# A change to a kernel

A Trainium2 kernel in raw Bass. Each change is traced through the code before it is run; then its result is given, and at the end why.

## The inputs

From the reference program:

~~~python
D_MODEL = 1024
BATCH = 1
SEQ = 512
DEPTH = 1
PLE_DIM = 256
D_MIX = D_MODEL
CONV_WIDTH = D_MIX // 2
CONV_HEADS = 8
POOL_WIDTH = D_MIX - CONV_WIDTH
POOL_WINDOWS = (2, 4, 8, 16)
POOL_GROUP = POOL_WIDTH // len(POOL_WINDOWS)
IN_PROJ_WIDTH = 3 * CONV_WIDTH + POOL_WIDTH
CONV_K = 3
PEER_HEADS = 8
PEER_QDIM = 256
PEER_HALF = PEER_QDIM // 2
N_KEYS = 128
N_EXPERTS = N_KEYS * N_KEYS
PEER_TOPK = 16
TOKEN_BLOCK = 128
EPS = 1e-6
DEPTH_2 = 2
CTX_LEN = 256
GRID_W = 64
N_MIXERS = 3
ROPE_BASE = 10000.0
BLOCK = 128
A_HEADS = 16
A_KV_HEADS = 4
A_GROUP = A_HEADS // A_KV_HEADS
A_HEAD_DIM = D_MODEL // A_HEADS
A_WIDTH = A_HEADS * A_HEAD_DIM
A_KV_WIDTH = A_KV_HEADS * A_HEAD_DIM
A_IN = 2 * A_WIDTH + 2 * A_KV_WIDTH
WINDOW = 128
B_HEADS = 16
B_NOPE = 64
B_ROPE = 32
B_V = 64
B_Q_LORA = D_MODEL // 2
B_KV_LORA = D_MODEL // 4
B_WIDTH = B_HEADS * B_V
B_IN = B_Q_LORA + B_KV_LORA + B_ROPE + B_WIDTH
C_INNER = 2 * D_MODEL
C_HEAD_DIM = 64
C_HEADS = C_INNER // C_HEAD_DIM
def setup_inputs(seed=0):
    out = dict(first_inputs(seed))
    for name, value in second_inputs(seed + 1).items():
        if name != "x":
            out[name + "_2"] = value
    return out
def setup_inputs(seed=0):
    import zlib
    import numpy as np
    out = dict(_drawn_inputs(seed))
    spreads = {}
    factors = {'g_ple': 7.696,
     'ctx_2': 3.675,
     'ada_b_2': 7.697,
     'norm_g_2': 8.0,
     'a_sink_2': 8.0,
     'b_q_norm_2': 8.0,
     'b_w_uq_2': 3.58,
     'b_kv_norm_2': 8.0}
    for name, (base, spread) in spreads.items():
        noise = np.random.default_rng([zlib.crc32(name.encode()), seed]).standard_normal(out[name].shape)
        drawn = base * np.exp(spread * noise) if base else spread * noise
        out[name] = __import__('jax').numpy.asarray(drawn.astype(out[name].dtype))
    for name, factor in factors.items():
        out[name] = (out[name] * factor).astype(out[name].dtype)
    return out
~~~

## The kernel

This version passes the check below. Parts that the changes do not touch are left out, as marked.

~~~python
import math
from collections import Counter
import numpy as np
import concourse.bass as bass
from concourse import mybir
from concourse.alu_op_type import AluOpType as ALU
F32 = mybir.dt.float32
F32R = mybir.dt.float32r
U32 = mybir.dt.uint32
AF = mybir.ActivationFunctionType
AX = mybir.AxisListType
P = 128
T = 512
NT = T // P
C = 256
TC = T + C
D = 1024
KC = D // P
EPS = 1e-6
POOL_WINDOWS = (2, 4, 8, 16)
PAD = max(POOL_WINDOWS) // 2
HEADS, TOPK, KEYS = 8, 16, 128
ENTRIES = HEADS * TOPK
RING = 4
JOBS = 2 * NT
JOB_UNIT = [0, 8, 17, 29, 41, 53, 65, 77, 88]
UNDER_ROUTER = JOB_UNIT[-1]
LAST_UPS = 8
HID_RING, DOWN_RING, ROW_RING, ADA_RING = 4, 3, 4, 2
PICKED = P
N = T - PICKED
GROUP = 8
# ... lines 33 to 37 left out
QUAD = 4
QUADS = N // QUAD
A_SCALE = 64 ** -0.5
B_SCALE = 96 ** -0.5
# ... lines 42 to 49 stand in the diff
def columns(parts):
    at, out = 0, {}
    for name, n in parts.items():
        out[name] = (at, n)
        at += n
    return out, at
VEC, N_VEC = columns(VECTORS)
CON, N_CON = columns(CONSTANTS)
FIRST, N_UNITS = columns(UNITS)
def unit(name, n=0):
    return FIRST[name][0] + n
# ... lines 61 to 66 stand in the diff
        return [1, 2]
    if unit("up", i) < THREE_UNTIL - 1:
        return [i + 2]
    return [i + 1] if unit("up", i) >= THREE_UNTIL else []
def up_bank(i):
    return 4 + i % 2 if i <= UNDER_ROUTER else 4 + i % 4
W_IN = [12, 13, 14, 15, 4, 8, 5, 9, 6, 10, 7, 11, 0, 1, 2, 3]
# ... lines 74 to 89 stand in the diff
    def __init__(self, nc, known):
        self.nc, self.known = nc, known
        self.sems, self.count, self.value = {}, Counter(), {}
    def sem(self, name):
# ... lines 94 to 96 left out
    def tick(self, name, key, by=1):
        assert (name, key) not in self.value, (name, key)
        self.count[name] += by
        self.value[name, key] = self.count[name]
        return self.sem(name), by
    def at(self, name, key):
        value = self.known[name, key] if self.known else 1
        return self.sem(name), value
def write(nc, d, known):
    s = Signals(nc, known)
    tick, at = s.tick, s.at
    nc.alloc_sbuf_tensor("fence", [P, 92 * T], F32)
    arena = nc.alloc_sbuf_tensor_at("arena", [P, 92 * T], F32, offset=SBUF_AT)
    def area(first, *shape):
        flat = arena[:, first * T:first * T + math.prod(shape)]
# ... lines 112 to 116 left out
    def columns_at(first, n):
        return arena[:, first:first + n]
    def rounded(name, first, *shape):
        return nc.alloc_sbuf_tensor_at(name, [P, *shape], F32R, offset=SBUF_AT + int(first * T * 4))[
            tuple(slice(None) for _ in range(len(shape) + 1))]
    slots = [area(2 * i, KC, P) for i in range(RING)]
    h = area(16, KC, T)
    xn = area(24, KC, T)
    xh, xl = rounded("x_high", 48, KC, T), rounded("x_low", 56, KC, T)
# ... lines 126 to 133 stand in the diff
    eps = nc.alloc_sbuf_tensor("eps", [P, 2], F32)
    first_of = nc.alloc_sbuf_tensor("first_of_quadrant", [P, 4], F32)[:, :]
    ada = nc.alloc_sbuf_tensor("ada", [P, 2, 3, KC, 2], F32)
    rstd = nc.alloc_sbuf_tensor("rstd", [P, T], F32)
    squares = [nc.alloc_sbuf_tensor(f"square{i}", [P, T], F32) for i in range(SQUARE_RING)]
    gathered = nc.alloc_sbuf_tensor("gathered", [P, T], F32)[:, :]
    fin_gain = nc.alloc_sbuf_tensor("fin_gain", [P, KC], F32)
    small = nc.alloc_sbuf_tensor("small", [P, 16, 8], F32)
    psum = nc.alloc_psum_tensor("psum", [P, 8 * T], F32)
    bank = [psum[:, b * T:(b + 1) * T] for b in range(8)]
    x_turned = psum[:, 6 * T:8 * T]
    def V(name, col=0):
        first = VEC[name][0] + col
        return vec[:, first:first + 1]
    def K(name, rows=slice(0, P)):
        first, n = CON[name]
        return con[rows, first:first + n]
    z, up = area(32, 4, T), area(36, 4, T + 2 * PAD)
# ... lines 152 to 154 left out
    mix = area(24, KC, T)
# ... lines 156 to 188 left out
    ctx, hc = area(32, KC, C), area(36, KC, C)
# ... lines 190 to 205 left out
    cq_h = [rounded(f"cq{c}_high", first, T) for c, first in enumerate((25, 47, 75, 90))]
    cq_l = rounded("cq_low", 40, 4, T)
    ckv_h, ckv_l = rounded("ckv_high", 87, 2, TC), rounded("ckv_low", 84, 2, TC)
    kr = area(72, 2, TC)
    kh_h = [rounded("keys0_high", 32, 2, TC), rounded("keys1_high", 35, 2, TC)]
    kh_l = [rounded("keys0_low", 72, 2, TC), rounded("keys1_low", 26, 2, TC)]
    qh_h = [rounded("queries0_high", 38, 2, T), rounded("queries1_high", 30, 2, T)]
    qh_l = [rounded("queries0_low", 8, 2, T), rounded("queries1_low", 62, 2, T)]
    q_rot = [area(70, T), area(71, T)]
    wv, vp = area(26, 2, D), area(48, TC // P, D)
# ... lines 216 to 221 stand in the diff
    wq_h, wq_l = (w[:, 0:1024].rearrange("p (k n) -> p k n", n=256) for w in (pair_h, pair_l))
    wk_h, wk_l = (w[:, 1024:1280].rearrange("p (k n) -> p k n", n=128) for w in (pair_h, pair_l))
    W_PIECES = (slice(0, 640), slice(640, 1280))
    FIRST_BANKS = (7, 6, 4, 5)
    b_prob = [columns_at(44 * T, TC), columns_at(44 * T + TC, TC), columns_at(60 * T, TC)]
    b_probt = [[area(first + 3 * half, TC // P, 2 * P) for half in range(2)] for first in (64, 10)]
    rope_rows = (slice(64, P), slice(0, 64))
    plain_rows = (slice(0, 64), slice(64, P))
# ... lines 230 to 250 stand in the diff
        if name == "a_x":
            return fin_gain[:, c:c + 1]
        layer, j = "ab".index(name[0]), int(name.endswith("ctx"))
        return ada[:, layer, 1, c, j:j + 1]
    def shift_of(name, c):
        if name in ("mix", "ffn", "ple"):
            return None
        layer, j = "ab".index(name[0]), int(name.endswith("ctx"))
        return ada[:, layer, 0, c, j:j + 1]
    def norm_parts(name):
        return (ch, cl) if name.endswith("ctx") else (xh, xl)
    A_JOBS, B_JOBS = 16 * (TC // P), 16 * NT
# ... lines 263 to 266 left out
    def b_job(j):
        pair, rest = divmod(j, 2 * NT)
        return pair, rest % 2, rest // 2
    B_BANKS = [6, 7, 1, 5, 0, 4, 3, 2]
# ... lines 271 to 276 stand in the diff
    for name, n in [("w_in", n) for n in range(16)] + [("w_o", n) for n in range(8)] + [
            ("w_q", n // 3 * 2 + n % 3 // 2) for n in range(24)]:
        ADA_AT.setdefault(unit(name, n), []).append(len([j for js in ADA_AT.values() for j in js]))
    def taken(n):
# ... lines 281 to 288 left out
    ROW_STEPS = [("job", j) for j in range(JOBS)] + [("up", n) for n in range(1, KEYS - UNDER_ROUTER)] + [
        ("down", e) for e in range(KEYS)]
# ... lines 291 to 319 left out
    def tensor(PE):
        PE.wait_ge(*at("filled", "eps"))
        def sum_up(name, what, start, stop):
# ... lines 323 to 325 left out
            part = width // 4
# ... lines 327 to 335 left out
        def gathered_sums(name):
            chunks, width, _ = NORMS[name]
            PE.wait_ge(*at("gathered", (name, chunks - 2)))
            sum_up(name, sums[name][:, 0:width], True, False)
            PE.wait_ge(*at("squared", (name, chunks - 1)))
            sum_up(name, square(name, chunks - 1), False, True).then_inc(*tick("norm_sum", (name, chunks - 1)))
        def spread(name):
            part = NORMS[name][1] // 4
            if name == "mix":
                PE.wait_ge(*at("filled", "first"))
            PE.wait_ge(*at("rstd", name))
            for g in range(4):
                last = PE.matmul(bank[SPREAD[name]][:, g * part:(g + 1) * part], first_of[:, g:g + 1].to_broadcast([P, P]),
                                 inverse[name][:, 0:part], start=True, stop=True)
            last.then_inc(*tick("spread", name))
        def chunk(u, b, k, parts, start, stop):
            w = BUFFER[u]
            if parts is not None:
                PE.wait_ge(*at("low", (parts, k)))
# ... lines 355 to 359 left out
        def on_x_pair(u, banks, parts):
            PE.wait_ge(*at("weights", u))
# ... lines 362 to 368 left out
        def dense(u, b, rh, rl, n, m, parts, ks, done, order=range(KC)):
# ... lines 370 to 385 left out
        def on_x(u, b, m=P, parts=None, order=range(KC)):
            PE.wait_ge(*low_done(u))
            dense(u, b, xh, xl, T, m, parts, KC, ("unit", u), order)
# ... lines 389 to 438 left out
        for half in range(2):
# ... lines 440 to 599 left out
        def a_scores(j):
# ... lines 601 to 614 left out
            if t < NT:
                first = tiles[0]
# ... lines 617 to 694 left out
        for piece in range(2, 8):
# ... lines 696 to 746 left out
        PE.wait_ge(*at("low", ("wv", 1)))
        PE.wait_ge(*at("low", ("b_ckv_x", 1)))
        PE.wait_ge(*at("low", ("b_ckv_ctx", 1)))
        for n in range(2 * (TC // P)):
# ... lines 751 to 755 left out
            out, tokens, features = bank[B_BANKS[n % 8]], slice(t * P, (t + 1) * P), slice(half * T, (half + 1) * T)
# ... lines 757 to 761 left out
        def project(pair, step):
            b = FIRST_BANKS[step] if pair == 0 else 7
            if step < 2:
# ... lines 765 to 770 left out
                elif step == 0:
                    PE.wait_ge(*at("w_low", (pair, 1)))
                    PE.wait_ge(*at("q_turned", (pair - 1, 1)))
                    PE.wait_ge(*at("q_low", (pair - 1, 1)))
# ... lines 775 to 784 left out
            if pair == 0 and i == 0:
                PE.wait_ge(*at("low", ("b_cq", 3)))
# ... lines 787 to 791 left out
            else:
                PE.wait_ge(*at("q_turned", (pair, 0)))
                PE.wait_ge(*at("q_low", (pair, 0)))
# ... lines 795 to 799 left out
        def b_scores(j):
            pair, half, t = b_job(j)
            p, rows = pair % 2, slice(t * P, (t + 1) * P)
            if j >= 2:
                PE.wait_ge(*at("exped", ("b", j - 2)))
# ... lines 805 to 807 left out
            if t == 0:
                PE.wait_ge(*at("q_low", (pair, half)))
# ... lines 810 to 813 left out
            for cols in (slice(0, T), slice(T, TC)):
# ... lines 815 to 818 left out
        def b_weigh(pair, two, piece):
            if piece == 0:
                PE.wait_ge(*at("prob_t", ("b", 8 * pair + 4 * two + 3)))
                if pair and two == 0:
                    PE.wait_ge(*at("b_gated", pair - 1))
            for half in range(2):
                head = 2 * pair + half
                last = PE.matmul(bank[6][64 * half:64 * half + 64, two * 2 * P:(two + 1) * 2 * P],
                                 vp[:, piece, head * 64:(head + 1) * 64], b_probt[two][half][:, piece, :],
# ... lines 828 to 833 stand in the diff
        b_scores(1)
        PE.wait_ge(*at("q_turned", (0, 1)))
        PE.wait_ge(*at("q_low", (0, 1)))
        for j in range(B_JOBS):
            pair, half, t = b_job(j)
            turn("b", j, b_prob, TC // P)
            if j + 2 < B_JOBS:
# ... lines 841 to 863 stand in the diff
            if u >= N_UNITS:
                return
            ACT.wait_ge(*at(f"slot{u % RING}_loaded", u))
            if BEFORE[u] is not None:
                ACT.wait_ge(*at("unit", BEFORE[u]))
            ACT.activation(wh[BUFFER[u]], slots[u % RING], AF.Copy).then_inc(*tick("weights_high", u))
        def square_chunk(name, c):
            at_ring = SQUARES.index((name, c))
            if at_ring >= SQUARE_RING:
                ACT.wait_ge(*at(*square_read(*SQUARES[at_ring - SQUARE_RING])))
            scale = {"a_x": V("g_final", c), "final": EPS ** 0.5}.get(name, 1.0)
            ACT.activation(square(name, c), norm_src[name][:, c, :], AF.Square, scale=scale).then_inc(
                *tick("squared", (name, c)))
        def root(name):
            chunks, width, b = NORMS[name]
            ACT.wait_ge(*at("norm_sum", (name, chunks - 1)))
            bias = eps[:, 1:2] if name == "a_x" else eps[:, 0:1]
            scale = 1.0 / (EPS * chunks * P) if name == "final" else 1.0 / (chunks * P)
            if name in SPREAD:
                width //= 4
            ACT.activation(inverse[name][:, 0:width], bank[b][:, 0:width], AF.Sqrt, bias=bias, scale=scale).then_inc(
                *tick("rooted", name))
        def highs(name):
            for c in range(NORMS[name][0]):
                high = norm_parts(name)[0][:, c, :]
                ACT.wait_ge(*at("normed", (name, c)))
                if shift_of(name, c) is None:
                    ACT.activation(high, normed_at(name, c), AF.Copy).then_inc(*tick("high", (name, c)))
                else:
                    ACT.activation(high, normed_at(name, c), AF.Identity, bias=shift_of(name, c)).then_inc(
# ... lines 894 to 896 left out
        def high_part(name, k, src, high):
            ACT.activation(high, src, AF.Copy).then_inc(*tick("high", (name, k)))
# ... lines 899 to 907 left out
        for n in range(16):
# ... lines 909 to 914 left out
            if n % 2 == 0 and n < 12:
                ACT.wait_ge(*at("unit", u))
                ACT.activation(up[:, n, PAD:PAD + T] if n < 4 else z[:, (n - 4) // 2, :], bank[n % 4], AF.Copy).then_inc(
                    *tick(*taken(n)))
            if n % 2 == 0 and 6 <= n <= 12:
                c = (n - 6) // 2
                ACT.wait_ge(*at("z", c))
                ACT.activation(mix[:, c, :], z[:, c, :], AF.Copy, scale=V("conv_w", 4 + c)).then_inc(*tick("conv0", c))
        for g in range(4):
            ACT.wait_ge(*at("pool_sum", g))
            ACT.activation(mix[:, 4 + g, :], bank[4 + g], AF.Copy, scale=V("pool_scale", g)).then_inc(
# ... lines 926 to 975 left out
        for half in range(2):
# ... lines 977 to 982 left out
        def gelu_rows(step):
            for g in GELU_AT.get(step, []):
                part = row_act[:, g * GROUP:(g + 1) * GROUP]
# ... lines 986 to 1121 left out
        def a_turn(j):
# ... lines 1123 to 1131 left out
            if near:
                first = tiles[0] * 2 * P + (t + 1) * P
# ... lines 1134 to 1193 left out
        for n in range(4):
# ... lines 1195 to 1197 left out
            ACT.activation(cq[:, n, :], bank[B_BANKS[n]], AF.Copy).then_inc(*tick("cq", n))
# ... lines 1199 to 1206 left out
        for n in range(KC):
# ... lines 1208 to 1215 left out
            ACT.activation(b_go[:, n, :], bank[B_BANKS[n]], AF.Silu).then_inc(*tick("b_silu", n))
            if n == 0:
                ACT.wait_ge(*at("cq", 3))
                square_chunk("b_cq", 3)
                ACT.wait_ge(*at("normed", ("b_ckv_x", 1)))
                root("b_cq")
            elif n == 2:
                for c in range(2):
                    ACT.wait_ge(*at("normed", ("b_ckv_x", c)))
                    high_part("b_ckv_x", c, ckv[:, c, 0:T], ckv_h[:, c, 0:T])
            elif n == 3:
                for c in range(2):
                    ACT.wait_ge(*at("normed", ("b_ckv_ctx", c)))
                    high_part("b_ckv_ctx", c, ckv[:, c, T:TC], ckv_h[:, c, T:TC])
            elif n == 4:
                for i in range(2):
                    ACT.wait_ge(*at("roped", ("kr", i)))
                    ACT.activation(kh_h[1][rope_rows[i], i, :], kr[rope_rows[i], i, :], AF.Copy)
                    ACT.activation(kh_h[0][rope_rows[i], i, :], kr[rope_rows[i], i, :], AF.Copy).then_inc(*tick("kr_high", i))
            elif n == 5:
                for c in range(4):
                    ACT.wait_ge(*at("normed", ("b_cq", c)))
# ... lines 1238 to 1242 left out
        def pair_high(pair, piece):
            if piece == 0:
# ... lines 1245 to 1247 left out
                else:
                    ACT.wait_ge(*at("weights", unit("b_gate", 7)))
            ACT.activation(pair_h[:, W_PIECES[piece]], pair_w[:, W_PIECES[piece]], AF.Copy).then_inc(
                *tick("w_high", (pair, piece)))
        for n in range(2 * (TC // P)):
            t, half = divmod(n, 2)
            ACT.wait_ge(*at("v_up", n))
            ACT.activation(vp[:, t, half * T:(half + 1) * T], bank[B_BANKS[n % 8]], AF.Copy).then_inc(*tick("vp", n))
            if n in (4, 5):
                pair_high(0, n - 4)
        def project(pair, step):
            k, q = kh_h[pair % 2], qh_h[pair % 2]
            src = bank[FIRST_BANKS[step] if pair == 0 else 7]
            if step < 2:
                cols, n = (slice(0, T), T) if step == 0 else (slice(T, TC), C)
                ACT.wait_ge(*at("k_up", (pair, step)))
                ACT.activation(k[0:64, 0, cols], src[0:64, 0:n], AF.Copy).then_inc(*tick("k_high", (pair, step, 0)))
                ACT.activation(k[64:P, 1, cols], src[64:P, 0:n], AF.Copy).then_inc(*tick("k_high", (pair, step, 1)))
            else:
                i = step - 2
                ACT.wait_ge(*at("q_up", (pair, i)))
                ACT.activation(q[plain_rows[i], i, :], src[plain_rows[i], :], AF.Copy,
                               scale=B_SCALE).then_inc(*tick("q_high", (pair, i)))
        def turned_high(pair, i):
            ACT.wait_ge(*at("q_turned", (pair, i)))
            ACT.activation(qh_h[pair % 2][rope_rows[i], i, :], q_rot[i][rope_rows[i], :], AF.Copy).then_inc(
# ... lines 1274 to 1276 left out
        def b_turn(j):
            pair, half, t = b_job(j)
            ACT.wait_ge(*at("prob_turned", ("b", j)))
            if half == 0 and t % 2 == 0 and pair:
# ... lines 1281 to 1286 stand in the diff
                turned_high(0, step - 2)
        b_exponents(0)
        pair_high(1, 0)
        b_exponents(1)
        pair_high(1, 1)
        for j in range(B_JOBS):
            pair, place = j // 8 + 1, j % 8
            b_turn(j)
            if pair < 8:
                if place < 2:
                    project(pair, place)
                elif place == 5:
                    project(pair, 3)
# ... lines 1300 to 1324 stand in the diff
            if u >= N_UNITS:
                return
            DVE.wait_ge(*at("weights_high", u))
            DVE.tensor_tensor(wl[BUFFER[u]], slots[u % RING], wh[BUFFER[u]].bitcast(F32), ALU.subtract).then_inc(
                *tick("weights", u))
        def invert(name):
            width = NORMS[name][1]
            one = inverse[name][:, 0:width // 4 if name in SPREAD else width]
            DVE.wait_ge(*at("rooted", name))
            DVE.reciprocal(one, one).then_inc(*tick("rstd", name))
            if name in SPREAD:
                DVE.wait_ge(*at("spread", name))
            else:
                DVE.wait_ge(*at("rstd", name))
        def normalise_chunk(name, c):
            by = bank[SPREAD[name]] if name in SPREAD else inverse[name]
            DVE.scalar_tensor_tensor(normed_at(name, c), norm_src[name][:, c, :], gain_of(name, c),
                                     by[:, 0:NORMS[name][1]], ALU.mult, ALU.mult).then_inc(
                                         *tick("normed", (name, c)))
        def norm_low(name, c):
            high, low = (x[:, c, :] for x in norm_parts(name))
            shift = shift_of(name, c)
            DVE.wait_ge(*at("high", (name, c)))
            DVE.scalar_tensor_tensor(low, normed_at(name, c), 0.0 if shift is None else shift, high.bitcast(F32),
                                     ALU.add, ALU.subtract).then_inc(*tick("low", (name, c)))
        def norm(name):
            invert(name)
            chunks = NORMS[name][0]
            for c in range(chunks):
                normalise_chunk(name, c)
                if name in SPLIT_NORMS and c:
                    norm_low(name, c - 1)
            if name in SPLIT_NORMS:
                norm_low(name, chunks - 1)
        def low_part(name, k, src, high, low):
            DVE.wait_ge(*at("high", (name, k)))
            DVE.tensor_tensor(low, src, high.bitcast(F32), ALU.subtract).then_inc(*tick("low", (name, k)))
# ... lines 1362 to 1364 left out
        def modulate(u):
            for j in ADA_AT[u]:
                DVE.wait_ge(*at(f"ada{j % ADA_RING}_in", j))
# ... lines 1368 to 1378 left out
        for n in range(16):
# ... lines 1380 to 1383 left out
            if n in (1, 3):
                DVE.wait_ge(*at("unit", u))
                DVE.tensor_copy(up[:, n, PAD:PAD + T], bank[n % 4]).then_inc(*tick(*taken(n)))
            elif n % 2 and n < 12:
# ... lines 1388 to 1390 left out
                DVE.tensor_tensor(z[:, c, :], bank[n % 4], z[:, c, :], ALU.mult).then_inc(*tick(*taken(n)))
            elif n >= 8 and n % 2 == 0:
# ... lines 1393 to 1397 left out
                DVE.scalar_tensor_tensor(y[:, 0:T - 1], z[:, c, 1:T], V("conv_w", 8 + c), y[:, 0:T - 1],
                                         ALU.mult, ALU.add).then_inc(*tick("conv2", c))
            if n >= 12:
# ... lines 1401 to 1403 left out
                DVE.tensor_tensor(mix[:, c, :], bank[n % 4], mix[:, c, :], ALU.mult).then_inc(*tick(*taken(n)))
# ... lines 1405 to 1539 left out
        def one_hots(i):
            b = i % 4
            first = PICKED + i * QUAD
# ... lines 1543 to 1596 left out
        first = VEC["g_final"][0]
# ... lines 1598 to 1665 left out
            DVE.tensor_scalar(pr[:, 0:n], pr[:, 0:n], sm[:, 3:4], None, ALU.mult).then_inc(*tick("normed", (key, j)))
# ... lines 1667 to 1723 left out
        for n in range(2):
            context_sum(unit("b_kv", n), (1, 5)[n], ckv[:, n, T:TC]).then_inc(*tick("ckv_ctx", n))
# ... lines 1726 to 1740 left out
        for n in range(KC - 1):
# ... lines 1742 to 1750 left out
            elif n == 5:
                for i in range(2):
                    turned = rope_rows[i]
                    DVE.wait_ge(*at("kr_high", i))
                    DVE.tensor_tensor(kh_l[0][turned, i, :], kr[turned, i, :], kh_h[0][turned, i, :].bitcast(F32),
                                      ALU.subtract).then_inc(*tick("kr_low", i))
# ... lines 1757 to 1761 left out
        def pair_low(pair, piece):
            cols = W_PIECES[piece]
            DVE.wait_ge(*at("w_high", (pair, piece)))
            DVE.tensor_tensor(pair_l[:, cols], pair_w[:, cols], pair_h[:, cols].bitcast(F32), ALU.subtract).then_inc(
                *tick("w_low", (pair, piece)))
        for piece in range(2):
# ... lines 1768 to 1777 left out
        def keys_low(pair, part):
            p, src = pair % 2, bank[FIRST_BANKS[part] if pair == 0 else 7]
            cols, n = (slice(0, T), T) if part == 0 else (slice(T, TC), C)
            for half, rows in enumerate((slice(0, 64), slice(64, P))):
                DVE.wait_ge(*at("k_high", (pair, part, half)))
                last = DVE.tensor_tensor(kh_l[p][rows, half, cols], src[rows, 0:n], kh_h[p][rows, half, cols].bitcast(F32),
                                         ALU.subtract)
            last.then_inc(*tick("k_low", (pair, part)))
        def query_turn(pair, i):
            turned = rope_rows[i]
            DVE.wait_ge(*at("q_up", (pair, i)))
            DVE.scalar_tensor_tensor(q_rot[i][turned, :], bank[FIRST_BANKS[i + 2] if pair == 0 else 7][turned, :], B_SCALE,
                                     both_b[turned, :], ALU.mult, ALU.mult).then_inc(*tick("q_turned", (pair, i)))
        def query_low(pair, i):
            p, plain = pair % 2, plain_rows[i]
            DVE.wait_ge(*at("q_high", (pair, i)))
            DVE.scalar_tensor_tensor(qh_l[p][plain, i, :], bank[FIRST_BANKS[i + 2] if pair == 0 else 7][plain, :], B_SCALE,
                                     qh_h[p][plain, i, :].bitcast(F32), ALU.mult, ALU.subtract).then_inc(
                *tick("q_low", (pair, i)))
        def turned_low(pair, i):
            p, turned = pair % 2, rope_rows[i]
            DVE.wait_ge(*at("q_turned_high", (pair, i)))
            DVE.tensor_tensor(qh_l[p][turned, i, :], q_rot[i][turned, :], qh_h[p][turned, i, :].bitcast(F32),
                              ALU.subtract).then_inc(*tick("q_turned_low", (pair, i)))
        def b_gates(pair):
# ... lines 1803 to 1808 stand in the diff
        for i in range(2):
            query_turn(0, i)
            query_low(0, i)
            turned_low(0, i)
# ... lines 1813 to 1816 left out
        for j in range(B_JOBS):
            pair, place = j // 8 + 1, j % 8
            if pair > 1 and place == 4:
                b_gates(pair - 2)
            if j + 1 < B_JOBS:
# ... lines 1822 to 1827 stand in the diff
                b_maxima(j + 2)
            if pair < 8:
                if place < 2:
# ... lines 1831 to 1835 left out
                elif place == 4:
                    query_turn(pair, 1)
                elif place == 5:
                    query_low(pair, 1)
# ... lines 1840 to 1858 stand in the diff
        POOL.memset(first_of, 0.0)
        POOL.memset(eps[:, 0:1], EPS).then_inc(*tick("filled", "eps"))
        POOL.wait_ge(*at("filled", "eps"))
        for g in range(4):
            last = POOL.memset(first_of[32 * g:32 * g + 1, g:g + 1], 1.0)
        last.then_inc(*tick("filled", "first"))
        POOL.wait_ge(*at("filled", "first"))
        def gather(name, c):
            total = sums[name][:, 0:NORMS[name][1]]
            if c == 0:
                return
            if c == 1:
                POOL.wait_ge(*at("squared", (name, 0)))
            else:
                POOL.wait_ge(*at("gathered", (name, c - 1)))
            POOL.wait_ge(*at("squared", (name, c)))
            POOL.tensor_tensor(total, square(name, 0) if c == 1 else total, square(name, c), ALU.add).then_inc(
                *tick("gathered", (name, c)))
        POOL.memset(up[:, :, 0:PAD], 0.0)
        POOL.memset(up[:, :, PAD + T:T + 2 * PAD], 0.0).then_inc(*tick("filled", "up"))
        POOL.wait_ge(*at("filled", "up"))
        POOL.wait_ge(*at("inv_count_loaded", 0))
        for g, w in enumerate(POOL_WINDOWS):
            POOL.wait_ge(*at(*taken(g)))
            src, span, have = up[:, g, :], 1, T + 2 * PAD
            while span < w:
                dst = win[int(math.log2(span)) % 2]
                have -= span
                POOL.tensor_tensor(dst[:, 0:have], src[:, 0:have], src[:, span:span + have], ALU.add).then_inc(
                    *tick("window", (g, span)))
                POOL.wait_ge(*at("window", (g, span)))
                src, span = dst, 2 * span
            lo = PAD - w // 2
            POOL.tensor_tensor(pooled[:, g, :], src[:, lo:lo + T], inv_count[:, g, :], ALU.mult).then_inc(
                *tick("window", (g, "mean")))
            POOL.wait_ge(*at("window", (g, "mean")))
            POOL.tensor_tensor(pooled[:, g, :], pooled[:, g, :], up[:, g, PAD:PAD + T], ALU.subtract).then_inc(
# ... lines 1896 to 1898 left out
        def fetch_row(j):
            if j >= len(ROWS):
                return
            if j >= ROW_RING:
                POOL.wait_ge(*at("row_used", j - ROW_RING))
# ... lines 1904 to 1906 left out
        for i in range(UNDER_ROUTER + 1):
            u = unit("up", i) + 1
            POOL.wait_ge(*at("weights_high", u))
            POOL.tensor_tensor(wl[BUFFER[u]], slots[u % RING], wh[BUFFER[u]].bitcast(F32), ALU.subtract).then_inc(
                *tick("weights_pool", u))
            if i == JOB_UNIT[2] + 1:
                POOL.wait_ge(*at("chosen", 0))
            if JOB_UNIT[2] + 1 <= i < JOB_UNIT[2] + 1 + ROW_RING:
                fetch_row(i - JOB_UNIT[2] - 1)
            for row in FETCH_AT.get(i, []):
# ... lines 1917 to 1920 left out
        for c in range(KC - 1):
            gather("a_ctx", c)
        for c in range(KC - 1):
            gather("a_x", c)
            gather("final", c)
        for c in range(6):
            gather("b_ctx", c)
# ... lines 1928 to 1935 stand in the diff
                SP.wait_ge(*low_done(u - RING))
            if unit("down") <= u < unit("ple"):
                e = u - unit("down")
# ... lines 1939 to 1945 stand in the diff
            SP.dma_start(dst, src).then_inc(*tick(name, key, 16))
        for c in range(4):
            load(f"x{c}_loaded", 0, h[:, 2 * c:2 * c + 2, :], d["x"][:, 2 * c:2 * c + 2, :])
        load_unit(0)
        load("vec_loaded", 0, vec[:, :], d["vectors"])
        load_unit(1)
        load("cond_loaded", 0, cond, d["cond"])
        def load_ada(j):
            if j >= ADA_RING:
                SP.wait_ge(*at("ada_used", (j - ADA_RING, 1)))
            load(f"ada{j % ADA_RING}_in", j, ada_w[j % ADA_RING], d["ada_w"][j, :, :])
        for j in range(ADA_RING):
            load_ada(j)
        for u in range(2, RING):
# ... lines 1960 to 1970 left out
        def load_hidden(e):
            if e >= HID_RING:
                SP.wait_ge(*at("hidden_low", e - HID_RING))
            SP.wait_ge(*at(f"hidden_out{e % 2}", e))
            load(f"hidden{e % HID_RING}_in", e, hidden[:, e % HID_RING, :], d["hidden"][e, :, :])
        def store_hidden(i):
            load_unit(unit("up", i) + RING + 1)
            SP.wait_ge(*at("gelued", i))
# ... lines 1979 to 1981 left out
        for n in range(1, KEYS - UNDER_ROUTER):
            store_hidden(UNDER_ROUTER + n)
            for part in range(STAGES):
                last = (part + 1) * (STAGE // QUAD) - 1
                if quads_before(n - 1) <= last < quads_before(n):
                    SP.wait_ge(*at("staged", last))
                    load(f"g_out{part % 2}", part, d["G"][part, :, :, :], stage[part % 2])
            if n == KEYS - UNDER_ROUTER - LAST_UPS + 2:
                for part in (0, 1):
                    SP.wait_ge(*at(f"g_out{part}", STAGES - 2 + part))
# ... lines 1992 to 1999 left out
        SP.wait_ge(*at("weighted", KEYS - 1))
# ... lines 2001 to 2003 left out
        for u in range(unit("a_k") + RING + 1, unit("b_out")):
            load_unit(u)
            if u == unit("b_gate") + RING:
                SP.wait_ge(*at("normed", ("b_ckv_ctx", 1)))
                load("wv_loaded", 0, wv, d["wv"])
                load("both_b_loaded", 0, both_b, d["both_b"])
        for pair in range(8):
            if pair:
                SP.wait_ge(*at("w_low", (pair - 1, 1)))
            else:
                SP.wait_ge(*at("weights", unit("b_gate", 7)))
            load("pair_loaded", pair, pair_w, d["pair_w"][pair, :, :])
        SP.wait_ge(*at("w_low", (7, 1)))
# ... lines 2017 to 2029 stand in the diff
    vector(nc.vector)
    gpsimd(nc.gpsimd)
    return s.value
# ... lines 2033 to 2044 left out
    for half in range(2):
# ... lines 2046 to 2052 left out
        at = CON[name][0]
# ... lines 2054 to 2067 left out
    both = np.concatenate([signed, cos, cos, signed]).astype(np.float32)
# ... lines 2069 to 2071 left out
def kernel(**inputs):
# ... lines 2073 to 2104 left out
    vectors = dict(
        g_mix=column(a["g_mix"]), g_ffn=column(a["g_ffn"]), g_ple=column(a["g_ple"]),
        g_final=column(a["g_final"]), conv_w=column(a["conv_w"]), pool_scale=column(a["pool_scale"]),
# ... lines 2108 to 2112 left out
    con, inv_count, both = constants()
# ... lines 2114 to 2135 left out
~~~

## The check

Each version is built for the chip and then run in the instruction-level simulator with its race detector on. The run must end, and the outputs must be finite and agree with the reference within bounds. A version can fail by a data race, a semaphore race, a deadlock, NaN or inf, wrong values, a read of memory that it has not written, or a refusal by the build. The simulator fills memory that was never written with NaN and refuses most reads of bytes that still belong to an earlier tile. The race detector takes semaphore waits and drains, with what follows from them, as order. Queue order serves between TensorE's matmuls and transposes, except in the row-tile case below; on another engine it does not order a compute instruction's write after an earlier compute instruction's read, whatever the distance. It also counts as data races, when nothing orders them, two engines on one PSUM bank and 32-partition quadrant, reads included; two matmuls from different row tiles of one tiling mode into one bank and quadrant; and two Pool instructions in which different Q7 cores both read or both write the same 16 partitions, the cores being counted from each operand's start partition. A wait on an engine's compute instruction covers its earlier compute instructions. Most reads of SBUF or PSUM bytes last written under another tensor's name are refused, padding included.

## Change 1, to the kernel above

~~~diff
--- before.py
+++ after.py
@@ -42,8 +42,9 @@
 WINDOW = 128
 MASKED = -1e30
 SBUF_AT = 16512
+HALF = T // 2
 UNITS = dict(w_in=16, w_o=8, w_q=16, up=KEYS, down=KEYS, ple=8, a_k=2, a_v=2, a_gate=8, a_q=8, a_out=8,
-             b_kv=2, b_kr=1, b_q=4, b_gate=8, b_out=8)
+             b_kv=2, b_kr=1, b_q=4, b_gate=8, b_out=16)
 VECTORS = dict(g_mix=8, g_ffn=8, g_ple=8, g_final=8, conv_w=12, pool_scale=4,
                ada_b=48, norm_g=16, final_g=8, sink=16, q_norm=4, kv_norm=2)
 CONSTANTS = dict(ident=P, rot_a=P, rot_b=P, iota=P, mask=3 * P, cos_a=T, sin_a=T, cos_b=T, sin_b=T)
@@ -61,6 +62,7 @@
 THREE_UNTIL = unit("up", 115)
 BUFFER = [u % 2 if u < unit("up") else (u - unit("up")) % 3 if u <= THREE_UNTIL else (u - THREE_UNTIL - 1) % 2
           for u in range(N_UNITS)]
+BUFFER[unit("b_out"):] = [(3, 4, 0, 1)[i % 4] for i in range(UNITS["b_out"])]
 BEFORE = [max((v for v in range(u) if BUFFER[v] == BUFFER[u]), default=None) for u in range(N_UNITS)]
 def split_ahead(i):
     if i == 0:
@@ -74,16 +76,16 @@
 MIX_ORDER = [4, 5, 6, 7, 0, 1, 2, 3]
 NORMS = {"mix": (KC, T, 0), "ffn": (KC, T, 4), "ple": (KC, T, 0), "a_ctx": (KC, C, 3), "a_x": (KC, T, 2),
          "final": (KC, T, 3), "b_ctx": (KC, C, 7), "b_x": (KC, T, 6), "b_ckv_x": (2, T, 4), "b_ckv_ctx": (2, C, 3),
-         "b_cq": (4, T, 2), "out": (KC, T, 1)}
+         "b_cq": (4, T, 2), "out0": (KC, HALF, 1), "out1": (KC, HALF, 3)}
 SPLIT_NORMS = ("mix", "ffn", "ple", "a_x", "a_ctx", "b_x", "b_ctx")
-GATHERED = ("ffn", "a_ctx", "a_x", "final", "b_x", "b_ctx", "out")
-SPREAD = {"mix": 4, "ffn": 4, "ple": 2, "a_x": 2, "b_x": 6, "b_ctx": 7, "out": 1}
+GATHERED = ("ffn", "a_ctx", "a_x", "final", "b_x", "b_ctx", "out0", "out1")
+SPREAD = {"mix": 4, "ffn": 4, "ple": 2, "a_x": 2, "b_x": 6, "b_ctx": 7, "out0": 1, "out1": 3}
 SQUARES = [(name, c) for name in ("mix", "ffn", "ple", "a_ctx") for c in range(KC)]
 SQUARES += [(name, c) for c in range(KC) for name in ("a_x", "final")]
 SQUARES += [(name, c) for c in range(6) for name in ("b_ctx", "b_x")]
 SQUARES += [(name, c) for name in ("b_ctx", "b_x") for c in (6, 7)]
 SQUARES += [("b_ckv_x", 0), ("b_ckv_x", 1), ("b_ckv_ctx", 0), ("b_ckv_ctx", 1)] + [("b_cq", c) for c in range(4)]
-SQUARES += [("out", c) for c in range(KC)]
+SQUARES += [(name, c) for name in ("out0", "out1") for c in range(KC)]
 SQUARE_RING = 3
 LAG = 3
 class Signals:
@@ -126,8 +128,8 @@
     c_both = rounded("ctx_both", 24, KC, 2 * C)
     ch, cl = c_both[:, :, 0:C], c_both[:, :, C:2 * C]
     hh, hl = rounded("hidden_high", 38, DOWN_RING, N), rounded("hidden_low", 41, DOWN_RING, N)
-    wh = [rounded(f"weights{i}_high", first, KC, P) for i, first in enumerate((64, 68, 10))]
-    wl = [rounded(f"weights{i}_low", first, KC, P) for i, first in enumerate((66, 70, 12))]
+    wh = [rounded(f"weights{i}_high", first, KC, P) for i, first in enumerate((64, 68, 10, 72, 88))]
+    wl = [rounded(f"weights{i}_low", first, KC, P) for i, first in enumerate((66, 70, 12, 74, 8))]
     vec = nc.alloc_sbuf_tensor("vec", [P, N_VEC], F32)
     con = nc.alloc_sbuf_tensor("con", [P, N_CON], F32)
     ones = nc.alloc_sbuf_tensor("ones", [P, P], F32)
@@ -216,6 +218,7 @@
     wv_h, wv_l = rounded("wv_high", 10, 2, D), rounded("wv_low", 26, 2, D)
     both_b = area(24, T)
     b_go = area(76, KC, T)
+    go_h, go_l = rounded("first_tokens_high", 84, KC, HALF), rounded("first_tokens_low", 40, KC, HALF)
     pair_w = area(0, 1280)
     pair_h, pair_l = rounded("pair_high", 2.5, 1280), rounded("pair_low", 5, 1280)
     wq_at = (slice(0, P), slice(P, 2 * P))
@@ -230,21 +233,21 @@
     xn_a = area(11, 4, T)
     rstd_2 = area(91, T)
     gathered_2 = area(10, T)
-    sums = {name: gathered_2 if name in ("a_ctx", "final", "b_ctx") else gathered for name in GATHERED}
-    inverse = {name: rstd_2 if name in ("a_ctx", "final", "b_ctx", "b_ckv_ctx") else rstd for name in NORMS}
+    sums = {name: gathered_2 if name in ("a_ctx", "final", "b_ctx", "out1") else gathered for name in GATHERED}
+    inverse = {name: rstd_2 if name in ("a_ctx", "final", "b_ctx", "b_ckv_ctx", "out1") else rstd for name in NORMS}
     def square(name, c):
         return squares[SQUARES.index((name, c)) % SQUARE_RING][:, 0:NORMS[name][1]]
     def square_read(name, c):
         if name in GATHERED and c < KC - 1:
             return "gathered", (name, max(c, 1))
         return "norm_sum", (name, c)
-    norm_src = {"mix": h, "ffn": h, "ple": h, "final": h, "a_x": h, "b_x": h, "out": h, "a_ctx": ctx, "b_ctx": ctx,
+    norm_src = {"mix": h, "ffn": h, "ple": h, "final": h, "a_x": h, "b_x": h, "out0": h[:, :, 0:HALF], "out1": h[:, :, HALF:T], "a_ctx": ctx, "b_ctx": ctx,
                 "b_cq": cq, "b_ckv_x": ckv[:, :, 0:T], "b_ckv_ctx": ckv[:, :, T:TC]}
-    norm_dst = norm_src | {"mix": xn, "ffn": xn, "ple": xn, "out": xn, "a_ctx": hc, "b_ctx": hc}
+    norm_dst = norm_src | {"mix": xn, "ffn": xn, "ple": xn, "out0": xn[:, :, 0:HALF], "out1": xn[:, :, HALF:T], "a_ctx": hc, "b_ctx": hc}
     def normed_at(name, c):
         return xn_a[:, c % 4, :] if name in ("a_x", "b_x") else norm_dst[name][:, c, :]
     def gain_of(name, c):
-        of = {"mix": "g_mix", "ffn": "g_ffn", "ple": "g_ple", "final": "g_final", "out": "final_g", "b_cq": "q_norm",
+        of = {"mix": "g_mix", "ffn": "g_ffn", "ple": "g_ple", "final": "g_final", "out0": "final_g", "out1": "final_g", "b_cq": "q_norm",
               "b_ckv_x": "kv_norm", "b_ckv_ctx": "kv_norm"}
         if name in of:
             return V(of[name], c)
@@ -271,6 +274,13 @@
     A_PIECES = {5: (0, (0, 1)), 0: (1, (2, 3)), 1: (1, (4, 5)), 2: (1, (6, 7))}
     B_PIECES = [0, 2, 2, 2]
     STEP_AT = {0: 0, 1: 1, 2: 2, 4: 3}
+    OUT_AT = [(7, 0), (7, 1), (6, 0), (7, 0), (7, 1), (0, 0), (2, 0), (7, 0)] + [(b, 0) for b in (4, 6, 0, 2) * 2]
+    OUT_FREED = {3: 0, 4: 1, 7: 3, 10: 5, 11: 6, 12: 8, 13: 9, 14: 10, 15: 11}
+    def out_bank(i):
+        b, half = OUT_AT[i]
+        return bank[b][:, half * HALF:(half + 1) * HALF]
+    def out_tokens(i):
+        return slice(0, HALF) if i < KC else slice(HALF, T)
     def quads_before(n):
         return min(QUADS, n * QUADS // (KEYS - UNDER_ROUTER - LAST_UPS))
     ADA_AT = {}
@@ -828,6 +838,33 @@
                                  start=piece == 0, stop=piece == 5)
             if piece == 5:
                 last.then_inc(*tick("weighed", ("b", pair, two)))
+        def out_unit(i):
+            u, out = unit("b_out", i), out_bank(i)
+            w, part = BUFFER[u], i // KC
+            if i == 0:
+                PE.wait_ge(*at("q_low", (7, 1)))
+                PE.wait_ge(*at("q_turned", (7, 1)))
+            elif i == 2:
+                PE.wait_ge(*at("b_gated", (7, 0)))
+            elif i in (5, 6):
+                PE.wait_ge(*at("exped", ("b", B_JOBS - 7 + i)))
+            elif i == 8:
+                PE.wait_ge(*at("prob_t", ("b", B_JOBS - 1)))
+            elif i == 9:
+                PE.wait_ge(*at("b_gated", (7, 1)))
+            if i in OUT_FREED:
+                PE.wait_ge(*at("b_out", OUT_FREED[i]))
+            PE.wait_ge(*low_done(u))
+            for k in range(KC):
+                if i == 0:
+                    PE.wait_ge(*at("go_low", k))
+                elif i == KC:
+                    PE.wait_ge(*at("low", ("b_go", k)))
+                high, low = (x[:, k, :] for x in (go_h, go_l)) if part == 0 else (x[:, k, HALF:T] for x in (xh, xl))
+                PE.matmul(out, wh[w][:, k, :], high, start=k == 0, stop=False)
+                PE.matmul(out, wh[w][:, k, :], low, start=False, stop=False)
+                last = PE.matmul(out, wl[w][:, k, :], high, start=False, stop=k == KC - 1)
+            last.then_inc(*tick("unit", u))
         for step in range(4):
             project(0, step)
         b_scores(0)
@@ -841,23 +878,24 @@
                 b_scores(j + 2)
             if pair < 7 and j % 8 in STEP_AT:
                 project(pair + 1, STEP_AT[j % 8])
-            if j >= 4:
+            if 4 <= j < B_JOBS - 4:
                 for piece in range(sum(B_PIECES[:j % 4]), sum(B_PIECES[:j % 4 + 1])):
                     b_weigh((j - 4) // 8, (j - 4) // 4 % 2, piece)
+            elif j == B_JOBS - 4:
+                for piece in range(6):
+                    b_weigh(7, 0, piece)
+            elif j > B_JOBS - 4:
+                out_unit(j - B_JOBS + 3)
         for piece in range(6):
             b_weigh(7, 1, piece)
-        for n in range(KC):
-            b = 2 * (n % 4)
-            if n >= 4:
-                PE.wait_ge(*at("b_out", n - 4))
-            elif n == 0:
-                PE.wait_ge(*at("exped", ("b", B_JOBS - 1)))
-                PE.wait_ge(*at("prob_t", ("b", B_JOBS - 1)))
-            elif n == 3:
-                PE.wait_ge(*at("b_gated", 7))
-            on_x(unit("b_out", n), b, parts="b_go" if n == 0 else None)
-        gathered_sums("out")
-        spread("out")
+        for i in range(3, 2 * KC):
+            out_unit(i)
+            if i == KC + 1:
+                gathered_sums("out0")
+            elif i == KC + 2:
+                spread("out0")
+        gathered_sums("out1")
+        spread("out1")
     def scalar(ACT):
         ACT.wait_ge(*at("filled", "eps"))
         def high_weights(u):
@@ -1281,6 +1319,8 @@
                 ACT.wait_ge(*at("weighed", ("b", pair - 1, t // 2)))
             ACT.activation(b_probt[t // 2][half][:, :, t % 2 * P:(t % 2 + 1) * P],
                            PT[:, 0:TC].rearrange("p (n c) -> p n c", c=P), AF.Copy).then_inc(*tick("prob_t", ("b", j)))
+        GO_AT = {54: (0, 1), 55: (2, 3), 56: (4, 5), 61: (6, 7)}
+        OUT_WEIGHTS_AT = [57, 58, 61]
         for step in range(4):
             project(0, step)
             if step >= 2:
@@ -1300,25 +1340,35 @@
                     turned_high(pair, 1)
                 elif place >= 6 and pair < 7:
                     pair_high(pair + 1, place - 6)
+            for k in GO_AT.get(j, ()):
+                ACT.wait_ge(*at("b_gated", k if k < 7 else (7, 0)))
+                ACT.activation(go_h[:, k, :], b_go[:, k, 0:HALF], AF.Copy).then_inc(*tick("go_high", k))
             if j + 2 < B_JOBS:
                 b_exponents(j + 2)
             if pair < 8 and place == 2:
                 project(pair, 2)
                 turned_high(pair, 0)
-        ACT.wait_ge(*at("weighed", ("b", 7, 0)))
-        high_weights(unit("b_out"))
-        ACT.wait_ge(*at("b_gated", 7))
-        for k in range(KC):
-            high_part("b_go", k, b_go[:, k, :], xh[:, k, :])
+            if j in OUT_WEIGHTS_AT:
+                if j == OUT_WEIGHTS_AT[2]:
+                    ACT.wait_ge(*at("weighed", ("b", 7, 0)))
+                high_weights(unit("b_out", OUT_WEIGHTS_AT.index(j)))
+        high_weights(unit("b_out", 3))
         load_root_table()
-        for n in range(KC):
-            high_weights(unit("b_out", n) + 1)
-            if n:
-                ACT.wait_ge(*at("b_out", n - 1))
-                square_chunk("out", n - 1)
-        ACT.wait_ge(*at("b_out", 7))
-        square_chunk("out", 7)
-        root("out")
+        for i in range(2 * KC):
+            high_weights(unit("b_out", i + 4))
+            if i:
+                ACT.wait_ge(*at("b_out", i - 1))
+                square_chunk(f"out{(i - 1) // KC}", (i - 1) % KC)
+            if i == 3:
+                ACT.wait_ge(*at("b_gated", (7, 1)))
+            if 3 <= i < 7:
+                for k in (2 * i - 6, 2 * i - 5):
+                    high_part("b_go", k, b_go[:, k, HALF:T], xh[:, k, HALF:T])
+            if i == KC + 1:
+                root("out0")
+        ACT.wait_ge(*at("b_out", 2 * KC - 1))
+        square_chunk("out1", KC - 1)
+        root("out1")
     def vector(DVE):
         DVE.wait_ge(*at("vec_loaded", 0))
         def low_weights(u):
@@ -1803,6 +1853,11 @@
             gx = b_go[:, pair, 0:T]
             DVE.wait_ge(*at("weighed", ("b", pair, 1)))
             DVE.tensor_tensor(gx, bank[6], gx, ALU.mult).then_inc(*tick("b_gated", pair))
+        def last_gates(part):
+            tokens = slice(part * HALF, (part + 1) * HALF)
+            gx = b_go[:, 7, tokens]
+            DVE.wait_ge(*at("weighed", ("b", 7, part)))
+            DVE.tensor_tensor(gx, bank[6][:, tokens], gx, ALU.mult).then_inc(*tick("b_gated", (7, part)))
         DVE.wait_ge(*at("both_b_loaded", 0))
         for part in range(2):
             keys_low(0, part)
@@ -1822,6 +1877,8 @@
                 b_normalise(j + 1)
             if j == 0:
                 pair_low(1, 1)
+            elif j == B_JOBS - 3:
+                last_gates(0)
             if pair < 8 and place == 3:
                 query_low(pair, 0)
             if j + 2 < B_JOBS:
@@ -1840,19 +1897,30 @@
                     turned_low(pair, 1)
                 elif pair < 7:
                     pair_low(pair + 1, place - 6)
-        b_gates(7)
-        low_weights(unit("b_out"))
-        DVE.wait_ge(*at("b_gated", 7))
-        for k in range(KC):
-            low_part("b_go", k, b_go[:, k, :], xh[:, k, :], xl[:, k, :])
-        for n in range(KC):
-            b, u = 2 * (n % 4), unit("b_out", n)
-            low_weights(u + 1)
+        low_weights(unit("b_out", 2))
+        for i in range(2 * KC):
+            u, n, tokens = unit("b_out", i), i % KC, out_tokens(i)
             DVE.wait_ge(*at("unit", u))
-            DVE.scalar_tensor_tensor(h[:, n, :], bank[b], ada[:, 1, 2, n, 0:1], h[:, n, :], ALU.mult, ALU.add).then_inc(
-                *tick("b_out", n))
-        DVE.wait_ge(*at("b_out", 7))
-        norm("out")
+            DVE.scalar_tensor_tensor(h[:, n, tokens], out_bank(i), ada[:, 1, 2, n, 0:1], h[:, n, tokens], ALU.mult,
+                                     ALU.add).then_inc(*tick("b_out", i))
+            if i == 0:
+                low_weights(unit("b_out", 3))
+            elif i == 2:
+                last_gates(1)
+                low_weights(unit("b_out", 4))
+                low_weights(unit("b_out", 5))
+            if i >= 2:
+                low_weights(u + 4)
+            if 3 <= i < 7:
+                for k in (2 * i - 6, 2 * i - 5):
+                    low_part("b_go", k, b_go[:, k, HALF:T], xh[:, k, HALF:T], xl[:, k, HALF:T])
+            if i == KC + 2:
+                invert("out0")
+            elif KC + 2 < i < KC + 7:
+                for c in (2 * (i - KC) - 6, 2 * (i - KC) - 5):
+                    normalise_chunk("out0", c)
+        DVE.wait_ge(*at("b_out", 2 * KC - 1))
+        norm("out1")
     def gpsimd(POOL):
         POOL.memset(ones[:, :], 1.0)
         POOL.memset(eps[:, 1:2], EPS * EPS)
@@ -1928,8 +1996,21 @@
             gather("b_x", c)
         gather("b_ctx", 6)
         gather("b_x", 6)
-        for c in range(KC - 1):
-            gather("out", c)
+        def first_tokens_low(k):
+            POOL.wait_ge(*at("go_high", k))
+            POOL.tensor_tensor(go_l[:, k, :], b_go[:, k, 0:HALF], go_h[:, k, :].bitcast(F32), ALU.subtract).then_inc(
+                *tick("go_low", k))
+        for k in range(6):
+            first_tokens_low(k)
+        for u in (unit("b_out"), unit("b_out", 1)):
+            POOL.wait_ge(*at("weights_high", u))
+            POOL.tensor_tensor(wl[BUFFER[u]], slots[u % RING], wh[BUFFER[u]].bitcast(F32), ALU.subtract).then_inc(
+                *tick("weights_pool", u))
+        for k in (6, 7):
+            first_tokens_low(k)
+        for name in ("out0", "out1"):
+            for c in range(KC - 1):
+                gather(name, c)
     def sync(SP):
         def load_unit(u):
             if RING <= u < N_UNITS:
@@ -1939,7 +2020,7 @@
                 SP.dma_start(slots[u % RING].rearrange("p k n -> p (k n)"), d["v_rows"][e * P:(e + 1) * P, :]).then_inc(
                     *tick(f"slot{u % RING}_loaded", u, 16))
             elif u < N_UNITS:
-                at_u = u if u < unit("down") else u - KEYS
+                at_u = u if u < unit("down") else u - KEYS if u < unit("b_out", KC) else u - KEYS - KC
                 SP.dma_start(slots[u % RING], d["stream"][at_u, :, :, :]).then_inc(
                     *tick(f"slot{u % RING}_loaded", u, 16))
         def load(name, key, dst, src):
@@ -2017,13 +2098,15 @@
         SP.wait_ge(*at("q_up", (7, 1)))
         for u in range(unit("b_out"), N_UNITS):
             load_unit(u)
+        for part, tokens in enumerate((slice(0, HALF), slice(HALF, T))):
+            for i in range(4):
+                SP.wait_ge(*at("normed", (f"out{part}", 2 * i + 1)))
+                load(f"out{i}_written", part, d["out"][:, 2 * i:2 * i + 2, tokens], xn[:, 2 * i:2 * i + 2, tokens])
         for i in range(4):
-            SP.wait_ge(*at("normed", ("out", 2 * i + 1)))
-            load(f"out{i}_written", 0, d["out"][:, 2 * i:2 * i + 2, :], xn[:, 2 * i:2 * i + 2, :])
-        for i in range(4):
-            SP.wait_ge(*at(f"out{i}_written", 0))
+            SP.wait_ge(*at(f"out{i}_written", 1))
     def low_done(u):
-        return at("weights_pool" if unit("up") < u <= unit("up", UNDER_ROUTER) + 1 else "weights", u)
+        by_pool = unit("up") < u <= unit("up", UNDER_ROUTER) + 1 or unit("b_out") <= u < unit("b_out", 2)
+        return at("weights_pool" if by_pool else "weights", u)
     sync(nc.sync)
     tensor(nc.tensor)
     scalar(nc.scalar)
~~~

### Trace

1. Hunks in order.
- Constants: `HALF` = 256; `b_out` grows from 8 to 16 units; the last 16 `BUFFER` entries cycle 3, 4, 0, 1.
- Norm tables: "out" becomes `out0`/`out1` (sum banks 1 and 3, 256 tokens each).
- Buffers: `wh[3]` at 72, `wl[3]` at 74, `wh[4]` at 88, `wl[4]` at 8; `go_h` at 84, `go_l` at 40.
- `sums`/`inverse`: `out1` uses `gathered_2` (10) and `rstd_2` (91).
- `OUT_AT`, `OUT_FREED`: PSUM bank halves and the waits that free them.
- PE: `out_unit`, with units 0 to 2 inside jobs 61 to 63 and the rest after.
- ACT: `GO_AT`, `OUT_WEIGHTS_AT`, a new tail.
- DVE: `last_gates`, a new tail.
- Pool: `first_tokens_low`, lows of units 0 and 1, gathers.
- SP: stream index, split stores; `low_done` gains two Pool units.

2. SBUF reuse by the new weights. `wh[3]` (72 to 74) lies on `kh_l[0]` (72 to 75), which pair 6 scores read. ACT writes it at j = 57, after waiting `prob_turned` 57; PE issued `b_scores(55)` at j = 53, so that wait covers it. `wl[3]` (74 to 76) also lies on `cq_h[2]` (75), last read by `q_up (7, 1)` at PE j = 52; Pool writes after `weights_high`. `wl[4]` (8 to 10) lies on `qh_l[0]`, again pair 6. `wh[4]` (88 to 90) lies on `ckv_h`, last read by `k_up (7, 1)`. All are closed by ACT's waits.

3. `go_h` (84 to 88) lies on `ckv_l` and the first unit of `ckv_h`; its first write is at ACT j = 54, after `project(7, 3)` at j = 53 waited `q_up (7, 1)`. `go_l` (40 to 44) lies on `cq_l`; Pool waits `go_high`, which follows the same point. Both are rounded F32R destinations read back under their own names. Bytes 40 to 44 end where `b_prob` begins.

4. Buffers 0 and 1. Unit 2's high goes to 64 to 66 over `b_probt[0]`; ACT waits `weighed ("b", 7, 0)` first, which closes it. Unit 3 (68 to 72) follows that wait too.

5. Could the early units deadlock? `out_unit(0)` at j = 61 needs `go_low` 6 and 7, so `b_gated (7, 0)`. DVE gives that at j = 61 after `weighed (7, 0)`, issued at PE j = 60 in the new block, which needs `prob_t` 59 and `b_gated` 6 (DVE j = 60). PE issued `turn` 61 and `b_scores(63)` before `out_unit(0)`, so ACT and DVE are not held. `out_unit(2)` needs `weights` of unit 2: ACT makes its high at j = 61, DVE its low after the loop, whose last needs are `exped` 63 and earlier. No cycle there.

6. Tail weights. ACT at i writes unit i + 4 after `BEFORE`, which is unit i. DVE makes low 2, then 3 at i = 0, then 4, 5 and 6 at i = 2, then i + 4; at i = 12 `low_weights` returns. PE unit 3 needs low 3, given at i = 0; unit 4 needs low 4 after `last_gates(1)`, which needs `weighed (7, 1)`, issued before unit 3. This runs.

7. Second-half parts. `xh`/`xl` columns 256 on lie over `vp`, `b_prob[2]` and `qh_l[1]`. ACT waits `b_gated (7, 1)` at i = 3, after the last `vp` read. Closed by that line.

8. PSUM, unit 0 against unit 1. `OUT_AT[0]` is (7, 0) and `OUT_AT[1]` is (7, 1): one bank, columns 0 to 255 and 256 to 511, on all 128 partitions. DVE reads unit 0 by `DVE.wait_ge(*at("unit", u))` and then `scalar_tensor_tensor(h[:, n, tokens], out_bank(i), ...)`. PE writes unit 1 at j = 62. What orders the two? `OUT_FREED` has no key 1, the `i ==` chain has no branch for 1, and `low_done` of unit 1 is a Pool signal tied to slots and `weights_high`. So PE does not wait `b_out` 0. On the other side, DVE waits only unit 0; the low of unit 2 before it waits ACT's j = 61 work, which does not depend on unit 1. The pair is unordered in both directions. The Trainium skill's PSUM page says disjoint columns of one bank and quadrant still collide between TensorE and VectorE, so the column split is no protection.

9. Is that only an incidental pair? Unit 3 at (7, 0) waits `OUT_FREED[3]` = 0, that is `b_out` 0, while DVE's read of unit 1 from (7, 1) follows it. PE's unit 3 write and DVE's `b_out` 1 read share bank 7. Unit 3's other wait is low 3, which DVE issues at i = 0, before `b_out` 1. Nothing orders this pair either. Unit 4 waits `b_out` 1, and its low 4 comes after `b_out` 2; but unit 3's result, read by `b_out` 3, then shares bank 7 with unit 4's write.

10. Bank 6. `out_unit(2)` writes (6, 0) after `b_gated (7, 0)`. PE then runs `b_weigh(7, 1, piece)`, writing `bank[6]` columns 256 to 511 with only `prob_t` 63 as its printed wait. DVE's `b_out` 2 reads bank 6 columns 0 to 255 after unit 2. Does the weigh wait `b_out` 2? No: for `two == 1` the `b_gated` wait is skipped as well, and `b_gated` would not name that read anyway. The `start=True` matmul clears written-bits only, so unit 2's finished data survive; the engine clash remains.

11. Remaining places. Later units alternate banks 4, 6, 0, 2 with `OUT_FREED` four back: unit 12 waits `b_out` 8, unit 13 `b_out` 9. Unit 10 at bank 0 waits `b_out` 5, unit 11 at bank 2 `b_out` 6. The values would be right: both halves use the same weights by `u - KEYS - KC`, and each norm sums its own 256 tokens. Score and transpose bank numbers stand in left-out lines and are not judged.

12. Weighing. SBUF reuse, slot loads and liveness close on printed waits. Three sets of accesses put PE writes and DVE reads in one bank and quadrant with no order: unit 1 against `b_out` 0, units 3 and 4 against `b_out` 1 and 3, and `b_weigh(7, 1)` against `b_out` 2. The first met is bank 7 at units 0 and 1. The forecast is a PSUM bank race.

Verdict before the run: it fails with a data race (chance of passing: 6 in 100).

### Result

The version failed with a data race.

~~~text
PsumBankConflict: PSUM bank conflict (core 0): DVE READ(psum) and the earlier PE WRITE(psum) both use PSUM bank 7, partitions 0-31, and nothing orders them: the earlier instruction is PE instruction #11527 and engine DVE is only synchronized with PE instructions through #11504.
Prior Instruction I-14996 :  PE Matmult out=[dt.float32@psum_set+3840:[[4096, 128], [1, 256]]] in=[dt.float32r@first_tokens_low_84_set+1280:[[2048, 128], [1, 256]], dt.float32r@weights4_high_59_set+640:[[1024, 128], [1, 128]]] start_tensor_calc=False stop_tensor_calc=False tile_size=(128, 128) tile_position=(0, 0) 
Current Instruction I-24933 : DVE TensorScalarPtr wait:S[unit]>=348 out=[dt.float32@arena_49_set+8192:[[47104, 128], [1, 256]]] in=[dt.float32@psum_set+3584:[[4096, 128], [1, 256]], dt.float32@ada_set+80:[[96, 128], [1, 1]], dt.float32@arena_49_set+8192:[[47104, 128], [1, 256]]] op0=AluOpType.mult reverse0=False op1=AluOpType.add reverse1=False apply_transpose=False is_tensor_scalar_addr=False is_scalar_tensor_tensor=True is_tensor_tensor_scan=False negate_second_output=False  update:S[b_out]++1
~~~

## Trying a fix

Step 8 found it: `psum_set+3840` is unit 1, `psum_set+3584` DVE's read of unit 0. Steps 9 and 10 name its siblings. DVE must read each shared bank after its second writer; later writers must wait for its last read, including unit 7 for `b_out` 4.

~~~diff
--- before.py
+++ after.py
@@ -276,5 +276,5 @@
     STEP_AT = {0: 0, 1: 1, 2: 2, 4: 3}
     OUT_AT = [(7, 0), (7, 1), (6, 0), (7, 0), (7, 1), (0, 0), (2, 0), (7, 0)] + [(b, 0) for b in (4, 6, 0, 2) * 2]
-    OUT_FREED = {3: 0, 4: 1, 7: 3, 10: 5, 11: 6, 12: 8, 13: 9, 14: 10, 15: 11}
+    OUT_FREED = {3: 1, 4: 1, 7: 4, 10: 5, 11: 6, 12: 8, 13: 9, 14: 10, 15: 11}
     def out_bank(i):
         b, half = OUT_AT[i]
@@ -1901,5 +1901,7 @@
         for i in range(2 * KC):
             u, n, tokens = unit("b_out", i), i % KC, out_tokens(i)
-            DVE.wait_ge(*at("unit", u))
+            if i == 2:
+                last_gates(1)
+            DVE.wait_ge(*at("unit", u + 1 if i in (0, 3) else u))
             DVE.scalar_tensor_tensor(h[:, n, tokens], out_bank(i), ada[:, 1, 2, n, 0:1], h[:, n, tokens], ALU.mult,
                                      ALU.add).then_inc(*tick("b_out", i))
@@ -1907,5 +1909,4 @@
                 low_weights(unit("b_out", 3))
             elif i == 2:
-                last_gates(1)
                 low_weights(unit("b_out", 4))
                 low_weights(unit("b_out", 5))
~~~

DVE now reads bank 7 for `b_out` 0 and 3 only after units 1 and 4, and bank 6 for `b_out` 2 only after `weighed (7, 1)`; units 3 and 7 wait `b_out` 1 and 4, which also puts unit 9 after `b_out` 2. No cycle appears: unit 1 needs only Pool's low, unit 4 its low from DVE at i = 2, and the weighing needs `prob_t` 63. The remaining risk is a second fault in left-out bank or buffer lines. Chance of passing: 85 in 100.

The patched version passed the check.

The run bears out the cause: with these orders the check passes; the patched version was not run on a chip. It cures the fault. Given up is the overlap of `b_out` 0 with unit 1, `b_out` 1 with unit 3, `b_out` 3 with unit 4, `b_out` 4 with unit 7 and `b_out` 2 with the last weighing. A PE wait for `b_out` 0 before unit 1 would be another place to order the first pair alone; it was not run. No run tested the bank 6 or unit 7 orders alone.

## Why change 1 failed

The case turns on one rule, from the check and the Trainium skill's PSUM page: one engine at a time per bank and quadrant, whatever the columns. The older kernel gave every unit a whole bank and waited `b_out` n − 4 before reusing it.

A chip would be harmed when the accesses overlap: that page measures `PSUM_COLLISION` and wrong reads even at disjoint columns. This kernel on a chip: not run.

The trace in hindsight. The forecast was right. Step 8 decided it and named the exact pair. Step 12's "Three sets of accesses" is an undercount: unit 7 at (7, 0) waits `b_out` 3, and its low is issued at i = 3, so it is also unordered with DVE's `b_out` 4 read of (7, 1); that makes four. The failing run settles only units 0 and 1; steps 9 and 10 and unit 7 follow from printed lines. The patched version orders all four sets and passes. Step 3's "Bytes 40 to 44" names the wrong unit: 40 and 44 count arena units of `T` floats; the overlap it judges is the same. Step 11 declined to judge score and transpose banks in left-out lines.

To carry over. When a change packs two results into column halves of one PSUM bank, check that every access of one engine to the bank, read or write, is ordered with every access of another engine to the same 32-partition quadrant of it, the other half's included, because the conflict goes by bank and quadrant and not by columns.
